# A change to a kernel

A Trainium2 kernel in raw Bass for eight cores. Each change is traced through the code before it is run; then its result is given, and at the end why.

## The inputs

From the reference program:

~~~python
D_MODEL = 1024
BATCH = 1
SEQ = 512
DEPTH = 2
N_MIXERS = 2
N_LAYERS_A = (DEPTH + N_MIXERS - 1) // N_MIXERS
N_LAYERS_B = DEPTH // N_MIXERS
D_FF = 2816
FFN_RESIDUAL_SCALE = 0.5
N_SUBLAYER_NORMS = 6
SGU_DIM = 2 * D_MODEL
SGU_GROUPS = 8
SGU_GROUP_DIM = SGU_DIM // SGU_GROUPS
CHUNK = 128
CONV_DIM = D_MODEL
CONV_WIDTH = 31
EPS = 1e-6
kernel_name = "hybrid_sgu_conformer_conv_macaron"
_drawn_inputs = setup_inputs
def setup_inputs(seed: int = 0) -> dict:
    key = jax.random.key(seed)
    ks = jax.random.split(key, 18)
    f32 = jnp.float32
    nrm = lambda k, shape, scale: (jax.random.normal(k, shape, f32) * scale).astype(f32)
    x = jax.random.normal(ks[0], (BATCH, SEQ, D_MODEL), f32)
    norm_g = 1.0 + nrm(ks[1], (DEPTH, N_SUBLAYER_NORMS, D_MODEL), 0.05)
    ff_w_gate = nrm(ks[2], (DEPTH, 2, D_MODEL, D_FF), D_MODEL ** -0.5)
    ff_w_up = nrm(ks[3], (DEPTH, 2, D_MODEL, D_FF), D_MODEL ** -0.5)
    ff_w_down = nrm(ks[4], (DEPTH, 2, D_FF, D_MODEL), D_FF ** -0.5)
    sgu_w_in = nrm(ks[5], (N_LAYERS_A, D_MODEL, 2 * SGU_DIM), D_MODEL ** -0.5)
    sgu_ln_g = 1.0 + nrm(ks[6], (N_LAYERS_A, SGU_DIM), 0.05)
    sgu_ln_b = nrm(ks[7], (N_LAYERS_A, SGU_DIM), 0.02)
    sgu_w_spatial = nrm(ks[8], (N_LAYERS_A, SGU_GROUPS, CHUNK, CHUNK), CHUNK ** -0.5)
    sgu_b_spatial = 1.0 + nrm(ks[9], (N_LAYERS_A, SGU_GROUPS, CHUNK), 0.1)
    sgu_w_out = nrm(ks[10], (N_LAYERS_A, SGU_DIM, D_MODEL), SGU_DIM ** -0.5)
    conv_w_pw1 = nrm(ks[11], (N_LAYERS_B, D_MODEL, 2 * CONV_DIM), D_MODEL ** -0.5)
    conv_w_dw = nrm(ks[12], (N_LAYERS_B, CONV_WIDTH, CONV_DIM), CONV_WIDTH ** -0.5)
    conv_b_dw = nrm(ks[13], (N_LAYERS_B, CONV_DIM), 0.02)
    conv_ln_g = 1.0 + nrm(ks[14], (N_LAYERS_B, CONV_DIM), 0.05)
    conv_ln_b = nrm(ks[15], (N_LAYERS_B, CONV_DIM), 0.02)
    conv_w_pw2 = nrm(ks[16], (N_LAYERS_B, CONV_DIM, D_MODEL), CONV_DIM ** -0.5)
    return {
        "x": x, "norm_g": norm_g,
        "ff_w_gate": ff_w_gate, "ff_w_up": ff_w_up, "ff_w_down": ff_w_down,
        "sgu_w_in": sgu_w_in, "sgu_ln_g": sgu_ln_g, "sgu_ln_b": sgu_ln_b,
        "sgu_w_spatial": sgu_w_spatial, "sgu_b_spatial": sgu_b_spatial, "sgu_w_out": sgu_w_out,
        "conv_w_pw1": conv_w_pw1, "conv_w_dw": conv_w_dw, "conv_b_dw": conv_b_dw,
        "conv_ln_g": conv_ln_g, "conv_ln_b": conv_ln_b, "conv_w_pw2": conv_w_pw2,
    }
def setup_inputs(seed=0):
    import zlib
    import numpy as np
    out = dict(_drawn_inputs(seed))
    spreads = {}
    factors = {'sgu_ln_b': 6.467, 'conv_ln_b': 5.229}
    for name, (base, spread) in spreads.items():
        noise = np.random.default_rng([zlib.crc32(name.encode()), seed]).standard_normal(out[name].shape)
        drawn = base * np.exp(spread * noise) if base else spread * noise
        out[name] = __import__('jax').numpy.asarray(drawn.astype(out[name].dtype))
    for name, factor in factors.items():
        out[name] = (out[name] * factor).astype(out[name].dtype)
    return out
~~~

## The kernel

This version passes the check below. Parts that the changes do not touch are left out, as marked.

~~~python
from contextlib import ExitStack
import numpy as np
import concourse.bass as bass
from concourse import mybir
F32 = mybir.dt.float32
F32R = mybir.dt.float32r
ACT = mybir.ActivationFunctionType
ALU = mybir.AluOpType
P = 128
CORES = 8
SEQ = 512
D_MODEL = 1024
KT = D_MODEL // P
# ... lines 14 to 17 left out
GROUPS = 8
GD = SGU_DIM // GROUPS
CHUNK = 128
TAPS = 31
EPS = 1e-6
N_NORMS = 12
OWN = SEQ // CORES
BEFORE = 32
MID = BEFORE + OWN
SLOTS = 192
BAND = 32
STRIPS = P // BAND
M, L = (0, 1, 2), (1, 2)
X = (4, 5)
XS = slice(BAND * X[0], BAND * (X[-1] + 1))
WIDE = 512
SLABS = 4
PIECE = SLABS * WIDE
HALF = WIDE // 2
Y_WIDE = D_MODEL // STRIPS
# ... lines 38 to 40 left out
QUARTER = HALF // STRIPS
TAIL = TAIL_STEPS * QUARTER
KIND, SUPERS, OUT_BANDS, OUT_CHUNKS, PRE, POST = range(6)
SUBS = [("ffn", [(n, X) for n in FFN_SUPERS], X, (3, 4, 4), 0, 1),
# ... lines 45 to 68 left out
        at = slot_of(piece)
# ... lines 70 to 95 left out
def bands_of(phase):
    if phase[0] == "in":
        return SUBS[phase[1]][SUPERS][phase[2]][1]
    return M if phase[0] == "mix" else SUBS[phase[1]][OUT_BANDS]
# ... lines 100 to 110 left out
PRE_UNITS = [["w", *X], ["w", *X, *M]] + [list(sub[SUPERS][0][1]) for sub in SUBS[2:]]
def pairs(units):
    return [tuple(units[n:n + 2]) for n in range(0, len(units), 2)]
def turn_pairs(q, n):
    steps, bands = SUBS[q][SUPERS][n]
    return (pairs([("w", s) for s in steps]) if q == 0 else []) + pairs(bands)
def turns():
    found = []
    for q, sub in enumerate(SUBS):
        found.append(("stat", q))
        if sub[KIND] == "ffn":
            found += [("turn", q, n, pair) for n in range(len(sub[SUPERS])) for pair in turn_pairs(q, n)]
            found += [("rows",)] if q == 0 else []
# ... lines 124 to 142 stand in the diff
O_DW_B = O_NORM + N_NORMS * KT
O_CLN_G = O_DW_B + KT
O_CLN_B = O_CLN_G + KT
O_DW = O_CLN_B + KT
N_PARAM = O_DW + KT * TAPS
class Signal:
    def __init__(self, sem, events):
        self.sem, self.events = sem, list(events)
        self.count = {e: i + 1 for i, e in enumerate(self.events)}
        self.raised = 0
    def at(self, event):
        return self.sem, self.count[event]
    def now(self, event):
        assert self.events[self.raised] == event, (self.events[self.raised], event)
        self.raised += 1
        return self.sem
def build_trunk(nc, x_in, params, spatial, causal, sgu_gain_shift, sgu_bias, weights, out):
    with ExitStack() as ctx:
# ... lines 161 to 165 left out
        def sb(name, shape, dt=F32, at=None):
            n = 4 * int(np.prod(shape[1:]))
            return nc.alloc_sbuf_tensor_at(name, shape, dt, offset=region(n) if at is None else at)
        x_fm = sb("x_fm", [P, KT, SLOTS])
        xs = sb("xs", [P, KT, SLOTS])
        sq = sb("sq", [P, KT, SLOTS])
        add_x = sb("add_x", [P, KT, BAND])
        parts_at = region(4 * 2 * KT * P)
        x_hi = sb("x_hi", [P, KT, P], F32R, at=parts_at)
        x_lo = sb("x_lo", [P, KT, P], F32R, at=parts_at + 4 * KT * P)
# ... lines 176 to 182 stand in the diff
        h_fm = sb("h_fm", [P, FT, MID], at=mid_at)
        v = sb("v", [P, STRIPS, WIDE], at=mid_at)
        v_x = sb("v_x", [P, len(X), WIDE], at=mid_at + 4 * STRIPS * WIDE)
        u = sb("u", [P, 3, WIDE], at=mid_at + 4 * 6 * WIDE)
        gated = sb("gated", [P, 3, WIDE], at=mid_at + 4 * 9 * WIDE)
        g_fm = sb("g_fm", [P, ST, MID], at=mid_at + 4 * 12 * WIDE)
        conv_in = sb("conv_in", [P, KT, MID], at=mid_at)
        conv_y = sb("conv_y", [P, KT, OWN], at=mid_at + 4 * KT * MID)
        conv_sq = sb("conv_sq", [P, KT, OWN], at=mid_at + 4 * KT * (MID + OWN))
        z_fm = sb("z_fm", [P, KT, OWN], at=mid_at + 4 * KT * (MID + 2 * OWN))
        taps_at = mid_at + 4 * KT * (MID + 3 * OWN)
# ... lines 194 to 199 stand in the diff
        h_at = region(4 * 6 * HALF)
        h = sb("h", [P, 6, HALF], at=h_at)
        y = sb("y", [P, 3, Y_WIDE], at=h_at)
        y_w = sb("y_w", [P, D_MODEL], at=h_at + 4 * 2 * Y_WIDE)
        w_mix = sb("w_mix", [P, GROUPS, MID])
        mask = sb("mask", [P, MID])
        w_mix_x = sb("w_mix_x", [P, STRIPS, len(X), 2, BAND])
        w_spatial_x = sb("w_spatial_x", [P, len(X), 2, BAND])
        mask_x = sb("mask_x", [P, len(X), BAND])
# ... lines 209 to 216 left out
        ones = sb("ones", [P, P])
        same_token = sb("same_token", [P, BAND])
        par = sb("par", [P, N_PARAM])
        eps = sb("eps", [P, 1])
# ... lines 221 to 245 left out
        bank = [ctx.enter_context(nc.psum_tensor(f"bank{i}", [P, WIDE], F32)) for i in range(8)]
        gains = par[:, O_NORM:O_DW_B].rearrange("p (n k) -> p n k", k=KT)
        dw_b = par[:, O_DW_B:O_CLN_G].rearrange("p (k o) -> p k o", o=1)
        cln_g, cln_b = par[:, O_CLN_G:O_CLN_B], par[:, O_CLN_B:O_DW]
        dw = par[:, O_DW:N_PARAM].rearrange("p (k j) -> p k j", j=TAPS)
        def col(c):
            return slice(c, c + 1)
        def strip(g):
            return slice(BAND * g, BAND * (g + 1))
        def tokens(band, n=1):
            return slice(BAND * band, BAND * (band + n))
        def gain_row(row):
            return gains[:, row, :].rearrange("p (k o) -> p k o", o=1).broadcast_to([P, KT, BAND])
# ... lines 259 to 264 left out
        def turn_bank(use):
            return bank[TURN_BANKS[TURNS.index(use) % 2]]
# ... lines 267 to 270 left out
        def turns_of(q, n):
            return [use for use in TURNS if use[0:3] == ("turn", q, n)]
        def out_operand(q, kt, band):
            if q == 1:
                return g_fm[:, kt, tokens(band)]
            if q == 4:
                return z_fm[:, kt, tokens(band - 1)]
            return h_x[:, kt, tokens(band - X[0])] if q == 0 else h_fm[:, kt, tokens(band)]
        def sem(name):
            return ctx.enter_context(nc.semaphore(name))
        is_kind = lambda q, kind: SUBS[q][KIND] == kind
# ... lines 282 to 287 left out
        const_ready = Signal(sem("const_ready"), ["eps", "four_eps", "ones", "zero", "ident", "w_mix_x"])
        masked = Signal(sem("masked"), ["whole"] + [(g, n) for g in range(STRIPS) for n in range(len(X))])
        squared = Signal(sem("squared"), [(0, w) for w in (0, 1, "four", "two", "one")]
                         + [(q, unit, w) for q in range(1, len(SUBS)) for unit in (["w"] if q == 1 else []) + list(SUBS[q - 1][OUT_BANDS])
                            for w in ("eight", "four", "two", "one")])
        hi_done = Signal(sem("hi_done"), [(p, j) for p in FIRST_PIECES for j in range(SLABS)] + SPLIT[len(FIRST_PIECES):])
        x_hi_done = Signal(sem("x_hi_done"), [(q, k) for q in range(2) for k in range(KT)])
        h_hi_done = Signal(sem("h_hi_done"), [t for t in TURNS if t[0:2] == ("turn", 0) and t[3] != X])
# ... lines 296 to 307 stand in the diff
        xs_first = Signal(sem("xs_first"), range(KT))
        h_lo_done = Signal(sem("h_lo_done"), h_hi_done.events)
        w_step = Signal(sem("w_step"), [("stats", 0), ("stats", 1), "mv", "ms", "inv"] + [("x", k) for k in range(KT)] + ["xs"])
        rows_kept = Signal(sem("rows_kept"), ["rows"])
        made = Signal(sem("made"), [e for e in in_units if not is_kind(e[0][1], "sgu")])
        pre_scaled = Signal(sem("pre_scaled"), range(len(SUBS)))
        y_step = Signal(sem("y_step"), [(q, band, w) for q, band in out_bands for w in ("stats", "mv", "ms")])
        post_scaled = Signal(sem("post_scaled"), out_bands)
        x_step = Signal(sem("x_step"), [(q, band, w) for q, band in out_bands
                                        for w in ("gain", "x") + (("xs",) if q < LAST else ())])
        v_step = Signal(sem("v_step"), [("stats", s) for s in range(STRIPS)] + ["mv"] + [(band, w) for band in X for w in ("stats", "mv")]
                        + ["inv"] + [("norm", s) for s in range(STRIPS)] + ["mean", "off", "square", "var", "x_inv"]
                        + [(band, "norm") for band in X])
        shifted = Signal(sem("shifted"), [(band, n) for band in M for n in range(2)])
        u_step = Signal(sem("u_step"), [(band, w) for band in M for w in ("gain", "shift")])
# ... lines 323 to 329 stand in the diff
        turn_done = Signal(sem("turn_done"), [t for t in TURNS if t != ("taps",)])
        mixed = Signal(sem("mixed"), M)
        w_turned = Signal(sem("w_turned"), range(2))
        y_moment = Signal(sem("y_moment"), out_bands)
        y_turned = Signal(sem("y_turned"), out_bands)
        tap_added = Signal(sem("tap_added"), SUM_ORDER)
        def raw(piece):
            return w_raw[:, slot_of(piece)]
        def raw_quarters(q, half, j, g):
            slot = slot_of(("in", q, FFN_SUPERS[-1][0], half))
# ... lines 340 to 344 left out
        def gate_or_up(phase, band, o):
            if not is_tail(phase) or band not in bands_of(phase):
                return sums(phase, band)[:, o * HALF:(o + 1) * HALF]
            return sums(phase, band)[:, 0:2 * TAIL].rearrange("p (s o c) -> p s o c", s=TAIL_STEPS, o=2)[:, :, o, :]
        def gated_part(of, phase, band):
            if not is_tail(phase) or band not in bands_of(phase):
                return of
            return of[:, 0:TAIL].rearrange("p (s c) -> p s c", s=TAIL_STEPS)
# ... lines 353 to 364 left out
        def emptied(phase, band):
# ... lines 366 to 373 left out
            return func_done.at((phase, band)) if is_kind(phase[1], "sgu") else made.at((phase, band))
        def turn_emptied(use):
            if use[0] == "stat":
                return rooted.at(("pre", use[1]))
            if use[0] == "moment":
                return rooted.at(("vx",)) if use[1] else v_step.at("mean")
            if use[0] == "rows":
                return rows_kept.at("rows")
# ... lines 382 to 390 stand in the diff
        def _(sp):
            for n, piece in enumerate(PIECES):
                if n < 2:
                    tiles = slice(n * SLABS, (n + 1) * SLABS)
                    sp.dma_start(x_fm[:, tiles, :], x_in[:, tiles, :]).then_inc(x_loaded[n], 16)
                before = SLOT_USERS[piece][0]
# ... lines 397 to 401 left out
                if n == SGU_TABLES_AFTER:
                    sp.dma_start(w_mix[:], spatial[:, 0]).then_inc(sgu_loaded, 16)
                    sp.dma_start(mask[:], causal[:, 0]).then_inc(sgu_loaded, 16)
                    for g in range(STRIPS):
                        for i, b in enumerate(X):
                            rows = strip(b % STRIPS)
                            sp.dma_start(w_spatial_x[strip(g), i], spatial[rows, 1, 2 * g:2 * g + 2, 0:BAND]).then_inc(sgu_loaded, 16)
                            sp.dma_start(mask_x[strip(g), i], causal[rows, 1, 0:BAND]).then_inc(sgu_loaded, 16)
                        for b in M:
                            sp.dma_start(s_bias[strip(g), b], sgu_bias[strip(b), 2 * g:2 * g + 2]).then_inc(sgu_loaded, 16)
                        columns = slice(g * WIDE, (g + 1) * WIDE)
                        sp.dma_start(sgu_gain[strip(g)], sgu_gain_shift[0, columns].partition_broadcast(BAND)).then_inc(sgu_loaded, 16)
                        sp.dma_start(sgu_shift[strip(g)], sgu_gain_shift[1, columns].partition_broadcast(BAND)).then_inc(sgu_loaded, 16)
            for band in L:
                sp.wait_ge(*x_step.at((LAST, band, "x")))
                sp.dma_start(out[:, :, tokens(band - 1)], x_fm[:, :, tokens(band)]).then_inc(out_stored, 16)
            sp.wait_ge(out_stored, 16 * len(L))
        SGU_DMAS = 2 + STRIPS * (2 * len(X) + len(M) + 2)
        @block.gpsimd
        def _(pool):
            pool.memset(eps[:], EPS).then_inc(const_ready.now("eps"), 1)
            pool.memset(four_eps[:], 4 * EPS).then_inc(const_ready.now("four_eps"), 1)
            pool.memset(ones[:], 1.0).then_inc(const_ready.now("ones"), 1)
# ... lines 425 to 429 left out
            def squares_first():
                for n in range(2):
                    tiles = slice(n * SLABS, (n + 1) * SLABS)
# ... lines 433 to 435 left out
                    pool.tensor_tensor(sq[:, tiles], x_fm[:, tiles], x_fm[:, tiles], ALU.mult).then_inc(squared.now((0, n)), 1)
                for n, before, word in ((4, 1, "four"), (2, "four", "two"), (1, "two", "one")):
                    pool.wait_ge(*squared.at((0, before)))
                    pool.tensor_tensor(sq[:, 0:n], sq[:, 0:n], sq[:, n:2 * n], ALU.add).then_inc(squared.now((0, word)), 1)
            def squares(q, unit):
                at = slice(0, P) if unit == "w" else tokens(unit)
                pool.wait_ge(*(x_lo_done.at((1, KT - 1)) if unit == "w" else x_step.at((q - 1, unit, "x"))))
                pool.wait_ge(*turn_done.at(("stat", q - 1)))
                pool.tensor_tensor(sq[:, :, at], x_fm[:, :, at], x_fm[:, :, at], ALU.mult).then_inc(squared.now((q, unit, "eight")), 1)
                for n, before, word in ((4, "eight", "four"), (2, "four", "two"), (1, "two", "one")):
                    pool.wait_ge(*squared.at((q, unit, before)))
                    pool.tensor_tensor(sq[:, 0:n, at], sq[:, 0:n, at], sq[:, n:2 * n, at], ALU.add).then_inc(squared.now((q, unit, word)), 1)
# ... lines 448 to 451 left out
            whole = mask[:].rearrange("p (o t) -> p o t", o=1).broadcast_to([P, GROUPS, MID])
            pool.tensor_tensor(w_mix[:], w_mix[:], whole, ALU.mult).then_inc(masked.now("whole"), 1)
            pool.wait_ge(*masked.at("whole"))
            for g in range(STRIPS):
                for i in range(len(X)):
                    part = mask_x[strip(g), i:i + 1, :].broadcast_to([BAND, 2, BAND])
                    pool.tensor_tensor(w_mix_x[strip(g), g, i], w_spatial_x[strip(g), i], part, ALU.mult).then_inc(masked.now((g, i)), 1)
# ... lines 459 to 463 left out
        def _(act):
            act.dma_start(par[:], params).then_inc(par_loaded, 16)
            act.preload_act_table(ACT.Sqrt)
            def pre_root_of(q):
                act.wait_ge(*turn_done.at(("stat", q)))
                n = len(PRE_UNITS[q])
                act.activation(pre_root[:, 0:n], turn_bank(("stat", q))[:, 0:n], ACT.Sqrt, scale=1.0 / D_MODEL,
                               bias=eps[:]).then_inc(rooted.now(("pre", q)), 1)
            def function(phase, unit):
# ... lines 473 to 476 left out
                scale = pre_inv[:, pre_column(q, unit)]
# ... lines 478 to 488 left out
                act.activation(gated_part(gate[:, i % 2, :], phase, unit), gate_or_up(phase, unit, 0), func,
                               scale=scale).then_inc(func_done.now((phase, unit)), 1)
            def copy_turn(use):
                _, q, n, pair = use
# ... lines 493 to 523 left out
            def first_ffn():
# ... lines 525 to 551 left out
                act.activation(w_root[:], w_ms[:], ACT.Sqrt, scale=4.0, bias=four_eps[:]).then_inc(rooted.now(("post", 0, "w")), 1)
                act.wait_ge(*w_step.at("inv"))
                for n in range(2):
                    act.activation(y_w[:, n * WIDE:(n + 1) * WIDE], sums(("out", 0), ("y", n))[:], ACT.Copy,
                                   scale=w_inv[:]).then_inc(y_w_scaled.now(n), 1)
# ... lines 557 to 562 left out
            def output(q):
                ffn = is_kind(q, "ffn")
                phase = ("out", q)
                bands = SUBS[q][OUT_BANDS]
                def root(band):
                    act.wait_ge(*y_moment.at((q, band)))
                    act.activation(post_root[:, col(bands.index(band))], square_root_column(phase, band), ACT.Sqrt,
                                   scale=1.0 if ffn else 1.0 / STRIPS, bias=four_eps[:] if ffn else eps[:]).then_inc(rooted.now(("post", q, band)), 1)
                def scaled(band):
                    pos = bands.index(band)
                    act.wait_ge(*post_scaled.at((q, band)))
                    act.activation(y[:, pos, :], sums(phase, band)[:, 0:Y_WIDE], ACT.Copy,
                                   scale=post_inv[:, col(pos)]).then_inc(y_scaled.now((q, band)), 1)
                if q == LAST:
                    for step in (root, scaled):
# ... lines 578 to 580 left out
                for band in bands:
                    root(band)
                    scaled(band)
                    if q == 0:
                        hi(PLACE["in", 1, X.index(band), 0] + STRIPS - 1)
            def scaled_taps():
                act.wait_ge(*turn_copied.at(("turn", 4, 0, pairs(M)[-1])))
                for n, j in enumerate(ACT_TAPS):
                    if n >= TAP_SLOTS:
                        act.wait_ge(*tap_added.at(ACT_TAPS[n - TAP_SLOTS]))
                    for k in range(KT):
                        ins = act.activation(tap_act[:, n % TAP_SLOTS, k, :], conv_in[:, k, CONV_AT + j:CONV_AT + j + OWN], ACT.Copy,
                                             scale=dw[:, k, j:j + 1])
                    ins.then_inc(act_tap.now(j), 1)
# ... lines 595 to 597 left out
            for q, sub in enumerate(SUBS):
# ... lines 599 to 602 left out
                if is_kind(q, "sgu"):
# ... lines 604 to 606 left out
                act.preload_act_table({"ffn": ACT.Silu, "sgu": ACT.Gelu_apprx_tanh, "conv": ACT.Sigmoid}[sub[KIND]])
                for n, (steps, bands) in enumerate(sub[SUPERS]):
                    if is_kind(q, "sgu") and n == 1:
                        act.preload_act_table(ACT.Sqrt)
                        act.wait_ge(*v_step.at("mv"))
                        act.activation(v_root[:], v_mv[:, 1:2], ACT.Sqrt, bias=eps[:]).then_inc(rooted.now(("v",)), 1)
                        act.wait_ge(*turn_done.at(("moment", 1)))
                        act.activation(vx_root[:], turn_bank(("moment", 1))[:, 0:len(X)], ACT.Sqrt, scale=1.0 / STRIPS,
                                       bias=eps[:]).then_inc(rooted.now(("vx",)), 1)
                        act.preload_act_table(ACT.Gelu_apprx_tanh)
                    for unit in units_of(("in", q, n)):
                        function(("in", q, n), unit)
                    for use in turns_of(q, n):
                        copy_turn(use)
# ... lines 621 to 636 stand in the diff
        def _(dve):
            def pre_inverse(q):
                n = len(PRE_UNITS[q])
                dve.wait_ge(*rooted.at(("pre", q)))
                dve.reciprocal(pre_inv[:, 0:n], pre_root[:, 0:n]).then_inc(pre_scaled.now(q), 1)
            def gate_product(phase, unit):
                i = in_units.index((phase, unit))
                if h_turn_before(i) is not None:
                    dve.wait_ge(*turn_done.at(h_turn_before(i)))
                dve.wait_ge(*func_done.at((phase, unit)))
                dve.scalar_tensor_tensor(out=gated_part(h[:, i % 6, :], phase, unit), in0=gate_or_up(phase, unit, 1),
                                         scalar=pre_inv[:, pre_column(phase[1], unit)], in1=gated_part(gate[:, i % 2, :], phase, unit),
                                         op0=ALU.mult, op1=ALU.mult).then_inc(made.now((phase, unit)), 1)
            def h_turn_before(i):
                if i < 6 or is_kind(in_units[i - 6][0][1], "sgu"):
# ... lines 652 to 664 left out
            def x_lo_of(q, k):
                dve.wait_ge(*x_hi_done.at((q, k)))
                dve.scalar_tensor_tensor(out=x_lo[:, k, :], in0=x_fm[:, k, 0:P], scalar=gains[:, SUBS[q][PRE], k:k + 1],
                                         in1=x_hi[:, k, :].bitcast(F32), op0=ALU.mult, op1=ALU.subtract).then_inc(x_lo_done.now((q, k)), 1)
            def h_lo_after(n, i, rest=False):
                uses = [use for use in turns_of(0, n) if use in h_lo_done.count]
                for use in uses[i:] if rest else uses[i:i + 1]:
                    first, many = 2 * use[3][0][1], 2 * len(use[3])
                    src = turn_bank(use)[:].rearrange("p (k i) -> p k i", i=P)[:, 0:many, :]
# ... lines 674 to 676 left out
            def first_ffn():
# ... lines 678 to 681 left out
                for k in range(KT):
# ... lines 683 to 686 left out
                    dve.tensor_scalar(xs[:, k, XS], x_fm[:, k, XS], gains[:, SUBS[0][PRE], k:k + 1], None, ALU.mult).then_inc(xs_first.now(k), 1)
# ... lines 688 to 702 left out
                for j in range(N_OUT[0] - 1):
                    lo(PLACE["out", 0, j] + PARTS_AT)
                    h_lo_after(len(SUBS[0][SUPERS]) - 1, j)
                    if j == ROWS_AFTER:
                        dve.wait_ge(*turn_done.at(("rows",)))
                        dve.tensor_copy(rowsum[:], turn_bank(("rows",))[:, 0:6].rearrange("p (b n) -> p b n", n=2)).then_inc(rows_kept.now("rows"), 1)
            def whole_output():
# ... lines 710 to 715 left out
                dve.scalar_tensor_tensor(out=w_ms[:], in0=w_mv[:, 0:1], scalar=w_mv[:, 0:1], in1=w_mv[:, 1:2],
                                         op0=ALU.mult, op1=ALU.add).then_inc(w_step.now("ms"), 1)
                dve.wait_ge(*rooted.at(("post", 0, "w")))
                dve.reciprocal(w_inv[:], w_root[:]).then_inc(w_step.now("inv"), 1)
# ... lines 720 to 754 left out
            def new_x(q, band):
# ... lines 756 to 763 left out
                if q < LAST:
                    dve.wait_ge(*x_step.at((q, band, "x")))
                    dve.tensor_tensor(xs[:, :, at], x_fm[:, :, at], gain_row(SUBS[q + 1][PRE]), ALU.mult).then_inc(x_step.now((q, band, "xs")), 1)
# ... lines 767 to 789 left out
            def v_moments():
# ... lines 791 to 800 left out
                dve.wait_ge(*rooted.at(("v",)))
                dve.reciprocal(v_inv[:], v_root[:]).then_inc(v_step.now("inv"), 1)
                dve.wait_ge(*v_step.at("inv"))
                for s in range(STRIPS):
                    dve.tensor_scalar(v[:, s, :], v[:, s, :], v_mv[:, 0:1], v_inv[:], ALU.subtract, ALU.mult).then_inc(v_step.now(("norm", s)), 1)
                dve.wait_ge(*turn_done.at(("moment", 0)))
                dve.tensor_scalar(vx_mean[:], turn_bank(("moment", 0))[:, 0:len(X)], 1.0 / STRIPS, None, ALU.mult).then_inc(v_step.now("mean"), 1)
                dve.wait_ge(*v_step.at("mean"))
                dve.tensor_tensor(vx_off[:], vx_mv[:, :, 0], vx_mean[:], ALU.subtract).then_inc(v_step.now("off"), 1)
                dve.wait_ge(*v_step.at("off"))
                dve.tensor_tensor(vx_off[:], vx_off[:], vx_off[:], ALU.mult).then_inc(v_step.now("square"), 1)
                dve.wait_ge(*v_step.at("square"))
                dve.tensor_tensor(vx_mv[:, :, 1], vx_mv[:, :, 1], vx_off[:], ALU.add).then_inc(v_step.now("var"), 1)
                shifts(0)
                dve.wait_ge(*rooted.at(("vx",)))
                dve.reciprocal(vx_inv[:], vx_root[:]).then_inc(v_step.now("x_inv"), 1)
                dve.wait_ge(*v_step.at("x_inv"))
                for i, band in enumerate(X):
                    dve.tensor_scalar(v_x[:, i, :], v_x[:, i, :], vx_mean[:, col(i)], vx_inv[:, col(i)], ALU.subtract,
                                      ALU.mult).then_inc(v_step.now((band, "norm")), 1)
            def shifts(band):
                dve.wait_ge(*rows_kept.at("rows"))
                dve.wait_ge(*parts_used.at(SPLIT[-1]))
                for n in range(2):
                    at = slice(n * GD, (n + 1) * GD)
                    dve.tensor_scalar(u_shift[:, band, at], sgu_shift[:, at], rowsum[:, band, n:n + 1], s_bias[:, band, n:n + 1], ALU.mult,
                                      ALU.add).then_inc(shifted.now((band, n)), 1)
            def scaled_u(band):
                dve.wait_ge(*func_done.at((("in", 1, 1), band)))
                dve.tensor_tensor(gated[:, band, :], u[:, band, :], sgu_gain[:], ALU.mult).then_inc(u_step.now((band, "gain")), 1)
                dve.wait_ge(*shifted.at((band, 1)))
                dve.tensor_tensor(u[:, band, :], u[:, band, :], u_shift[:, band, :], ALU.mult).then_inc(u_step.now((band, "shift")), 1)
            def gating(band):
                dve.wait_ge(*mixed.at(band))
                dve.wait_ge(*u_step.at((band, "gain")))
                dve.tensor_tensor(gated[:, band, :], sums(("mix", 1), band)[:], gated[:, band, :], ALU.mult).then_inc(mix_step.now((band, "mul")), 1)
                dve.wait_ge(*u_step.at((band, "shift")))
                dve.wait_ge(*mix_step.at((band, "mul")))
                dve.tensor_tensor(gated[:, band, :], gated[:, band, :], u[:, band, :], ALU.add).then_inc(mix_step.now((band, "add")), 1)
            def convolution():
                for pair in pairs(M):
                    dve.wait_ge(*turn_copied.at(("turn", 4, 0, pair)))
                taken = 0
                for n, j in enumerate(OWN_TAPS):
                    dve.tensor_tensor(tap_own[:, n % 2], conv_in[:, :, CONV_AT + j:CONV_AT + j + OWN], tap_weight(j),
                                      ALU.mult).then_inc(own_tap.now((j, "mul")), 1)
                    taken = tap_products(taken, 1)
                    dve.wait_ge(*own_tap.at((j, "mul")))
                    if n:
                        dve.wait_ge(*own_tap.at((OWN_TAPS[n - 1], "add")))
                    before = conv_y[:] if n else dw_b.broadcast_to([P, KT, OWN])
                    dve.tensor_tensor(conv_y[:], tap_own[:, n % 2], before, ALU.add).then_inc(own_tap.now((j, "add")), 1)
                    taken = tap_products(taken, 1)
# ... lines 854 to 871 stand in the diff
                    j = DVE_TAPS[i]
                    if i >= TAP_SLOTS:
                        dve.wait_ge(*tap_added.at(DVE_TAPS[i - TAP_SLOTS]))
                    dve.tensor_tensor(tap_dve[:, i % TAP_SLOTS], conv_in[:, :, CONV_AT + j:CONV_AT + j + OWN], tap_weight(j),
                                      ALU.mult).then_inc(dve_tap.now(j), 1)
                return last
            dve.wait_ge(*const_ready.at("ident"))
            dve.tensor_reduce(same_token[:], ident[:].rearrange("p (g i) -> p i g", g=STRIPS), mybir.AxisListType.X,
                              ALU.add).then_inc(token_ready.now("same"), 1)
# ... lines 881 to 883 left out
            for q, sub in enumerate(SUBS):
# ... lines 885 to 887 left out
                if is_kind(q, "sgu"):
                    dve.wait_ge(sgu_loaded, 16 * SGU_DMAS)
                    v_moments()
                    for band in M[1:]:
                        shifts(band)
                    for band in M:
                        scaled_u(band)
                    for band in M:
# ... lines 896 to 900 left out
                if is_kind(q, "conv"):
# ... lines 902 to 904 left out
        def _(pe):
            def wait_turn_bank(use):
                n = TURNS.index(use)
                if n >= len(TURN_BANKS):
                    pe.wait_ge(*turn_emptied(TURNS[n - len(TURN_BANKS)]))
# ... lines 910 to 913 left out
            def in_tile(q, n, half, j, band):
# ... lines 915 to 924 left out
                for g, s in enumerate(steps):
# ... lines 926 to 930 left out
                    ins = pe.matmul(sums(phase, band)[strip(g), :], xs[:, k, tokens(band)], raw(piece)[:, j * WIDE:(j + 1) * WIDE],
                                    start=(k == 0), stop=(k == KT - 1))
                    if last and j == SLABS - 1:
                        ins.then_inc(used.now(piece), 1)
                for g in range(STRIPS if is_tail(phase) else 0):
                    ins = pe.matmul(sums(phase, band)[strip(g), 0:2 * TAIL], xs[:, k, tokens(band)], raw_quarters(q, half, j, g),
                                    start=(k == 0), stop=(k == KT - 1))
                if is_tail(phase) and last and j == SLABS - 1:
                    ins.then_inc(used.now(("in", q, steps[0], half)), TAIL_STEPS)
                    for s in steps[1:]:
                        used.now(("in", q, s, half))
                if k == KT - 1 and not last:
                    ins.then_inc(filled.now((phase, band)), 1)
# ... lines 944 to 947 left out
            def whole_tile(q, n, half, j, s):
# ... lines 949 to 958 left out
                ins = three_products(sums(phase, unit)[:], x_hi[:, k, :], x_lo[:, k, :], w_part(w_hi, piece)[:, at], w_part(w_lo, piece)[:, at],
# ... lines 960 to 962 left out
            def whole_out(j):
# ... lines 964 to 970 left out
                for kk in range(2):
                    kt = 2 * j + kk
                    for n in range(2):
                        at = slice(kk * D_MODEL + n * WIDE, kk * D_MODEL + (n + 1) * WIDE)
                        ins = three_products(sums(("out", 0), ("y", n))[:], h_hi[:, kt, :], h_lo[:, kt, :], w_part(w_hi, piece)[:, at],
                                             w_part(w_lo, piece)[:, at], kt == 0, kt == 2 * N_OUT[0] - 1)
                ins.then_inc(parts_used.now(piece), 1)
            def whole_back(n):
                pe.wait_ge(*y_w_scaled.at(n))
                wait_sums(("out", 0), ("back", n))
                for m in range(SLABS):
                    at = n * WIDE + m * P
                    ins = pe.transpose(sums(("out", 0), ("back", n))[:, m * P:(m + 1) * P], y_w[:, at:at + P], ident[:])
                ins.then_inc(w_turned.now(n), 1)
            def row_sums():
# ... lines 986 to 988 left out
                for to in M:
                    for n in range(2):
                        ins = mix_products(turn_bank(use), to, n, slice(2 * to + n, 2 * to + n + 1), True)
                ins.then_inc(turn_done.now(use), 1)
            def mix_products(into, to, n, at, of_ones):
                for g in range(STRIPS):
                    of = ones[:, 0:1] if of_ones else v[:, g, n * GD:(n + 1) * GD]
                    ins = pe.matmul(into[strip(g), at], w_mix[:, 2 * g + n, tokens(to)], of, start=True, stop=(to != 0))
                for i in range(len(X) if to == 0 else 0):
                    of = ones[:, 0:1] if of_ones else v_x[:, i, n * GD:(n + 1) * GD]
                    for g in range(STRIPS):
                        ins = pe.matmul(into[strip(g), at], w_mix_x[:, g, i, n, :], of, start=False, stop=(i == len(X) - 1))
                return ins
            def stat(q):
                use = ("stat", q)
                wait_turn_bank(use)
                for pos, unit in enumerate(PRE_UNITS[q]):
                    if q:
                        pe.wait_ge(*squared.at((q, "w" if q == 1 and unit in M else unit, "one")))
                    elif pos == 0:
                        pe.wait_ge(*squared.at((0, "one")))
                    if unit == "w":
                        pe.matmul(turn_bank(use)[:, col(pos)], sq[:, 0, 0:P], ones[:, 0:1], start=True, stop=True)
                        continue
                    for g in range(STRIPS):
                        ins = pe.matmul(turn_bank(use)[strip(g), col(pos)], sq[:, 0, tokens(unit)], ones[:, 0:1], start=True, stop=True)
                ins.then_inc(turn_done.now(use), 1)
            def turn(use):
                _, q, n, pair = use
                wait_turn_bank(use)
                if is_kind(q, "sgu"):
                    pe.wait_ge(*mix_step.at((pair[0], "add")))
                    to = turn_bank(use)[:].rearrange("p (g m i) -> p m g i", g=STRIPS, i=BAND)
                    for m in range(STRIPS):
                        ins = pe.transpose(to[:, m], gated[:, pair[0], m * P:(m + 1) * P], ident[:])
                    ins.then_inc(turn_done.now(use), 1)
                    return
                phase = ("in", q, n)
                tail_to = turn_bank(use)[:].rearrange("p (t s n) -> p t s n", t=2, n=2 * BAND)
                to = turn_bank(use)[:].rearrange("p (t g m i) -> p t m g i", t=2, g=STRIPS, i=BAND)
                for t, band in enumerate(pair):
                    pe.wait_ge(*made.at((phase, band)))
                    of = h[:, in_units.index((phase, band)) % 6, :]
                    if band not in bands_of(phase):
                        for m in range(2):
                            at = slice((2 * t + m) * P, (2 * t + m + 1) * P)
                            ins = pe.transpose(turn_bank(use)[:, at], of[:, m * P:(m + 1) * P], ident[:])
                        continue
                    if is_tail(phase):
                        strips_of = ident[:].rearrange("p (a b i) -> p b a i", a=2, b=2)
                        for s in range(TAIL_STEPS):
                            for b in range(2):
                                ins = pe.matmul(tail_to[b * QUARTER:(b + 1) * QUARTER, t, s], of[:, s * QUARTER:(s + 1) * QUARTER],
                                                strips_of[:, b], start=True, stop=True)
                        continue
                    for m in range(2):
                        ins = pe.transpose(to[:, t, m], of[:, m * P:(m + 1) * P], ident[:])
                ins.then_inc(turn_done.now(use), 1)
            def out_tiles(q, j, band):
# ... lines 1048 to 1053 left out
                for kk in range(2):
                    kt = 2 * j + kk
                    for g in range(STRIPS):
                        at = kk * D_MODEL + g * Y_WIDE
                        ins = pe.matmul(sums(phase, band)[strip(g), 0:Y_WIDE], out_operand(q, kt, band), raw(piece)[:, at:at + Y_WIDE],
                                        start=(kt == 0), stop=(kt == 2 * N_OUT[q] - 1))
                if band == bands[-1]:
                    ins.then_inc(used.now(piece), 1)
                elif j == N_OUT[q] - 1:
                    ins.then_inc(filled.now((phase, band)), 1)
            def wait_operand(q, j, band):
                if is_kind(q, "ffn"):
                    n = next(n for n, (steps, _) in enumerate(SUBS[q][SUPERS]) if j in steps)
                    pair = next(pair for pair in turn_pairs(q, n) if band in pair)
                    pe.wait_ge(*turn_copied.at(("turn", q, n, pair)))
# ... lines 1069 to 1075 stand in the diff
                for g in range(STRIPS):
                    ins = pe.matmul(square_root_column(("out", q), band)[strip(g)], same_token[:], y_ms[:, col(pos)], start=True, stop=True)
                ins.then_inc(y_moment.now((q, band)), 1)
            def turn_back(q, band):
                pe.wait_ge(*y_scaled.at((q, band)))
                pos = SUBS[q][OUT_BANDS].index(band)
                to = turned_y(("out", q), band).rearrange("p (g m i) -> p m g i", g=STRIPS, i=BAND)
                for m in range(2):
                    ins = pe.transpose(to[:, m], y[:, pos, m * P:(m + 1) * P], ident[:])
                ins.then_inc(y_turned.now((q, band)), 1)
            def v_moment(n):
                use = ("moment", n)
                wait_turn_bank(use)
                pe.wait_ge(*v_step.at("var" if n else (X[-1], "mv")))
                for g in range(STRIPS):
                    ins = pe.matmul(turn_bank(use)[strip(g), 0:len(X)], same_token[:], vx_mv[:, :, n], start=True, stop=True)
                ins.then_inc(turn_done.now(use), 1)
            def mix(to):
# ... lines 1094 to 1098 left out
                for n in range(2):
                    ins = mix_products(sums(("mix", 1), to), to, n, slice(n * GD, (n + 1) * GD), False)
                ins.then_inc(mixed.now(to), 1)
            def add_taps():
                wait_turn_bank(("taps",))
                for n, j in enumerate(SUM_ORDER):
                    made_by, slots, of = (act_tap, tap_act, ACT_TAPS) if j in ACT_TAPS else (dve_tap, tap_dve, DVE_TAPS)
                    pe.wait_ge(*made_by.at(j))
# ... lines 1107 to 1119 stand in the diff
                    for j in range(SLABS):
                        in_tile(q, n, half, j, band)
                        if j == 1 and pos == 0:
                            middle()
                    after(pos)
            def out_chunk(q, pieces, middle, after):
# ... lines 1126 to 1133 left out
            def one_of(uses, pos):
                if pos < len(uses):
                    turn(uses[pos])
# ... lines 1137 to 1257 left out
        before, earlier = own[0] - BEFORE + np.arange(BEFORE), np.arange(chunk * CHUNK, own[0] - BEFORE)
    elif chunk:
        before, earlier = own[0] - BEFORE + np.arange(BEFORE), np.arange((chunk - 1) * CHUNK, own[0] - BEFORE)
    else:
        before, earlier = np.full(BEFORE, -1), np.arange(0)
# ... lines 1263 to 1272 left out
def kernel(x, norm_g, ff_w_gate, ff_w_up, ff_w_down, sgu_w_in, sgu_ln_g, sgu_ln_b, sgu_w_spatial, sgu_b_spatial,
# ... lines 1274 to 1296 left out
    for core in range(CORES):
# ... lines 1298 to 1301 left out
        to, of = slots[None, :MID], slots[:, None]
# ... lines 1303 to 1308 left out
        bias = np.zeros((MID, GROUPS), b_spatial.dtype)
        mid_there = there[:MID]
        bias[mid_there] = b_spatial[:, slots[:MID][mid_there] % CHUNK].T
# ... lines 1312 to 1322 left out
~~~

## The check

Each version is built for the chip and then run in the instruction-level simulator with its race detector on. The run must end, and the outputs must be finite and agree with the reference within bounds. A version can fail by a data race, a semaphore race, a deadlock, NaN or inf, wrong values, a read of memory that it has not written, or a refusal by the build. The simulator fills memory that was never written with NaN and refuses most reads of bytes that still belong to an earlier tile. The race detector takes semaphore waits and drains, with what follows from them, as order. Queue order serves between TensorE's matmuls and transposes, except in the row-tile case below; on another engine it does not order a compute instruction's write after an earlier compute instruction's read, whatever the distance. It also counts as data races, when nothing orders them, two engines on one PSUM bank and 32-partition quadrant, reads included; two matmuls from different row tiles of one tiling mode into one bank and quadrant; and two Pool instructions in which different Q7 cores both read or both write the same 16 partitions, the cores being counted from each operand's start partition. A wait on an engine's compute instruction covers its earlier compute instructions. Most reads of SBUF or PSUM bytes last written under another tensor's name are refused, padding included.

## Change 1, to the kernel above

~~~diff
--- before.py
+++ after.py
@@ -124,19 +124,18 @@
         elif sub[KIND] == "sgu":
             found += [("moment", 0), ("moment", 1)] + [("turn", q, 1, (band,)) for band in M]
         else:
-            found += [("turn", q, 0, pair) for pair in pairs(M)] + [("taps",), ("channels", 0), ("channels", 1)]
+            found += [("turn", q, 0, pair) for pair in pairs(M)] + [("taps",)] + [("channels", n, b) for n in range(2) for b in range(len(L))]
     return found
 TURNS = turns()
 TURN_BANKS = (6, 7)
-DVE_TAPS, ACT_TAPS, OWN_TAPS = range(0, 14), range(14, 22), range(22, TAPS)
+DVE_TAPS, ACT_TAPS, OWN_TAPS = range(0, 10), range(10, 20), range(20, TAPS)
 TAP_SLOTS = 4
 CONV_AT = BEFORE - (TAPS - 1)
 def sum_order():
     order, dve, act = [], list(DVE_TAPS), list(ACT_TAPS)
     while dve or act:
         order += [dve.pop(0)] if dve else []
-        if act and (len(order) % 3 == 2 or not dve):
-            order.append(act.pop(0))
+        order += [act.pop(0)] if act else []
     return order
 SUM_ORDER = sum_order()
 O_NORM = 0
@@ -176,7 +175,7 @@
         u_shift = sb("u_shift", [P, 3, WIDE], at=parts_at)
         tap_own = sb("tap_own", [P, 2, KT, OWN], at=parts_at)
         mid_at = region(4 * max(FT * (2 * P + 2 * BAND), (6 + 3 + 3) * WIDE + ST * MID,
-                                KT * (MID + 3 * OWN) + 2 * TAP_SLOTS * KT * OWN + 3 * OWN))
+                                KT * (MID + 3 * OWN) + 2 * TAP_SLOTS * KT * OWN + 4 * OWN))
         h_hi = sb("h_hi", [P, FT, P], F32R, at=mid_at)
         h_lo = sb("h_lo", [P, FT, P], F32R, at=mid_at + 4 * FT * P)
         h_x = sb("h_x", [P, FT, 2 * BAND], at=mid_at + 8 * FT * P)
@@ -194,6 +193,7 @@
         tap_dve = sb("tap_dve", [P, TAP_SLOTS, KT, OWN], at=taps_at)
         tap_act = sb("tap_act", [P, TAP_SLOTS, KT, OWN], at=taps_at + 4 * TAP_SLOTS * KT * OWN)
         ln_at = taps_at + 8 * TAP_SLOTS * KT * OWN
+        ln_sum = sb("ln_sum", [P, 2, OWN], at=ln_at + 8 * OWN)
         ln_root = sb("ln_root", [P, OWN], at=ln_at)
         ln_inv = sb("ln_inv", [P, OWN], at=ln_at + 4 * OWN)
         gate = sb("gate", [P, 2, HALF])
@@ -296,12 +296,12 @@
         func_done = Signal(sem("func_done"), in_units)
         turn_copied = Signal(sem("turn_copied"), [t for t in TURNS if t[0] == "turn" and t not in h_hi_done.count])
         rooted = Signal(sem("rooted"), [e for q in range(len(SUBS)) for e in [("pre", q)]
-                                        + ([("v",), ("vx",)] if is_kind(q, "sgu") else []) + ([("conv",)] if is_kind(q, "conv") else [])
+                                        + ([("v",), ("vx",)] if is_kind(q, "sgu") else []) + ([("conv", b) for b in range(len(L))] if is_kind(q, "conv") else [])
                                         + ([("post", q, "w")] if q == 0 else []) + [("post", q, band) for band in SUBS[q][OUT_BANDS]]])
         y_w_scaled = Signal(sem("y_w_scaled"), range(2))
         y_scaled = Signal(sem("y_scaled"), out_bands)
         act_tap = Signal(sem("act_tap"), ACT_TAPS)
-        conv_act = Signal(sem("conv_act"), ["squares"] + [("z", k) for k in range(KT)])
+        conv_act = Signal(sem("conv_act"), [("squares", b) for b in range(len(L))] + [("z", b, k) for b in range(len(L)) for k in range(KT)])
         token_ready = Signal(sem("token_ready"), ["same"])
         lo_done = Signal(sem("lo_done"), hi_done.events)
         x_lo_done = Signal(sem("x_lo_done"), x_hi_done.events)
@@ -323,7 +323,8 @@
         mix_step = Signal(sem("mix_step"), [(band, w) for band in M for w in ("mul", "add")])
         dve_tap = Signal(sem("dve_tap"), DVE_TAPS)
         own_tap = Signal(sem("own_tap"), [(j, w) for j in OWN_TAPS for w in ("mul", "add")])
-        conv_dve = Signal(sem("conv_dve"), ["sum", "centred", "inv", "scaled"])
+        conv_dve = Signal(sem("conv_dve"), [(w, b) for words in (["sum"], ["mean", "centred"], ["var"], ["inv", "scaled"])
+                                            for b in range(len(L)) for w in words])
         used = Signal(sem("used"), PIECES)
         parts_used = Signal(sem("parts_used"), SPLIT)
         filled = Signal(sem("filled"), [(phase, band) for phase in BASE for band in bands_of(phase)[:-1] if phase[0] != "mix"])
@@ -382,9 +383,9 @@
             if use in h_lo_done.count:
                 return h_lo_done.at(use)
             if use[0] == "taps":
-                return conv_dve.at("sum")
+                return conv_dve.at(("sum", len(L) - 1))
             if use[0] == "channels":
-                return conv_dve.at("centred") if use[1] == 0 else rooted.at(("conv",))
+                return conv_dve.at(("var" if use[1] else "mean", use[2]))
             return turn_copied.at(use)
         block = ctx.enter_context(nc.Block())
         @block.sync
@@ -621,16 +622,19 @@
                 if is_kind(q, "conv"):
                     scaled_taps()
                     act.preload_act_table(ACT.Sqrt)
-                    act.wait_ge(*conv_dve.at("centred"))
-                    act.activation(conv_sq[:], conv_y[:], ACT.Square).then_inc(conv_act.now("squares"), 1)
-                    act.wait_ge(*turn_done.at(("channels", 1)))
-                    act.activation(ln_root[:], turn_bank(("channels", 1))[:, 0:OWN], ACT.Sqrt, scale=1.0 / D_MODEL,
-                                   bias=eps[:]).then_inc(rooted.now(("conv",)), 1)
+                    for b in range(len(L)):
+                        act.wait_ge(*conv_dve.at(("centred", b)))
+                        act.activation(conv_sq[:, :, strip(b)], conv_y[:, :, strip(b)], ACT.Square).then_inc(conv_act.now(("squares", b)), 1)
+                    for b in range(len(L)):
+                        act.wait_ge(*conv_dve.at(("var", b)))
+                        act.activation(ln_root[:, strip(b)], ln_sum[:, 1, strip(b)], ACT.Sqrt, scale=1.0 / D_MODEL,
+                                       bias=eps[:]).then_inc(rooted.now(("conv", b)), 1)
                     act.preload_act_table(ACT.Silu)
-                    act.wait_ge(*conv_dve.at("scaled"))
-                    for k in range(KT):
-                        act.activation(z_fm[:, k, :], conv_y[:, k, :], ACT.Silu, scale=cln_g[:, k:k + 1],
-                                       bias=cln_b[:, k:k + 1]).then_inc(conv_act.now(("z", k)), 1)
+                    for b in range(len(L)):
+                        act.wait_ge(*conv_dve.at(("scaled", b)))
+                        for k in range(KT):
+                            act.activation(z_fm[:, k, strip(b)], conv_y[:, k, strip(b)], ACT.Silu, scale=cln_g[:, k:k + 1],
+                                           bias=cln_b[:, k:k + 1]).then_inc(conv_act.now(("z", b, k)), 1)
                 act.preload_act_table(ACT.Sqrt)
                 output(q)
         @block.vector
@@ -854,18 +858,28 @@
                 dve.wait_ge(*tap_added.at(SUM_ORDER[-1]))
                 dve.wait_ge(*own_tap.at((OWN_TAPS[-1], "add")))
                 summed = turn_bank(("taps",))[:].rearrange("p (k n) -> p k n", n=OWN)
-                dve.tensor_tensor(conv_y[:], summed, conv_y[:], ALU.add).then_inc(conv_dve.now("sum"), 1)
-                dve.wait_ge(*turn_done.at(("channels", 0)))
-                dve.scalar_tensor_tensor(out=conv_y[:], in0=on_tiles(turn_bank(("channels", 0))[:, 0:OWN]), scalar=-1.0 / D_MODEL, in1=conv_y[:],
-                                         op0=ALU.mult, op1=ALU.add).then_inc(conv_dve.now("centred"), 1)
-                dve.wait_ge(*rooted.at(("conv",)))
-                dve.reciprocal(ln_inv[:], ln_root[:]).then_inc(conv_dve.now("inv"), 1)
-                dve.wait_ge(*conv_dve.at("inv"))
-                dve.tensor_tensor(conv_y[:], conv_y[:], on_tiles(ln_inv[:]), ALU.mult).then_inc(conv_dve.now("scaled"), 1)
+                for b in range(len(L)):
+                    dve.tensor_tensor(conv_y[:, :, strip(b)], summed[:, :, strip(b)], conv_y[:, :, strip(b)], ALU.add).then_inc(conv_dve.now(("sum", b)), 1)
+                for b in range(len(L)):
+                    channel_sum(0, b, "mean")
+                    dve.wait_ge(*conv_dve.at(("mean", b)))
+                    dve.scalar_tensor_tensor(out=conv_y[:, :, strip(b)], in0=on_tiles(ln_sum[:, 0, strip(b)]), scalar=-1.0 / D_MODEL,
+                                             in1=conv_y[:, :, strip(b)], op0=ALU.mult, op1=ALU.add).then_inc(conv_dve.now(("centred", b)), 1)
+                for b in range(len(L)):
+                    channel_sum(1, b, "var")
+                for b in range(len(L)):
+                    dve.wait_ge(*rooted.at(("conv", b)))
+                    dve.reciprocal(ln_inv[:, strip(b)], ln_root[:, strip(b)]).then_inc(conv_dve.now(("inv", b)), 1)
+                    dve.wait_ge(*conv_dve.at(("inv", b)))
+                    dve.tensor_tensor(conv_y[:, :, strip(b)], conv_y[:, :, strip(b)], on_tiles(ln_inv[:, strip(b)]), ALU.mult).then_inc(conv_dve.now(("scaled", b)), 1)
+            def channel_sum(n, b, word):
+                dve.wait_ge(*turn_done.at(("channels", n, b)))
+                tiles = turn_bank(("channels", n, b))[:, 0:HALF].rearrange("p (k i) -> p i k", i=BAND)
+                dve.tensor_reduce(ln_sum[:, n, strip(b)], tiles, mybir.AxisListType.X, ALU.add).then_inc(conv_dve.now((word, b)), 1)
             def tap_weight(j):
                 return dw[:, :, j:j + 1].broadcast_to([P, KT, OWN])
             def on_tiles(ap):
-                return ap.rearrange("p (o n) -> p o n", o=1).broadcast_to([P, KT, OWN])
+                return ap.rearrange("p (o n) -> p o n", o=1).broadcast_to([P, KT, BAND])
             def tap_products(first, n):
                 last = min(first + n, len(DVE_TAPS))
                 for i in range(first, last):
@@ -1069,7 +1083,7 @@
                 elif is_kind(q, "sgu"):
                     pe.wait_ge(*turn_copied.at(("turn", q, 1, (band,))))
                 else:
-                    pe.wait_ge(*conv_act.at(("z", 2 * j + 1)))
+                    pe.wait_ge(*conv_act.at(("z", band - 1, 2 * j + 1)))
             def mean_square(q, band):
                 pe.wait_ge(*y_step.at((q, band, "ms")))
                 pos = SUBS[q][OUT_BANDS].index(band)
@@ -1107,13 +1121,12 @@
                     pe.matmul(turn_bank(("taps",))[:], ident[:], slots[:, of.index(j) % TAP_SLOTS].rearrange("p k n -> p (k n)"),
                               start=(n == 0), stop=(n == len(SUM_ORDER) - 1)).then_inc(tap_added.now(j), 1)
             def channel_sums(n):
-                use = ("channels", n)
-                wait_turn_bank(use)
-                pe.wait_ge(*(conv_act.at("squares") if n else conv_dve.at("sum")))
                 of = conv_sq if n else conv_y
-                for k in range(KT):
-                    ins = pe.matmul(turn_bank(use)[:, 0:OWN], ones[:], of[:, k, :], start=(k == 0), stop=(k == KT - 1))
-                ins.then_inc(turn_done.now(use), 1)
+                for b in range(len(L)):
+                    use = ("channels", n, b)
+                    wait_turn_bank(use)
+                    pe.wait_ge(*(conv_act.at(("squares", b)) if n else conv_dve.at(("sum", b))))
+                    pe.matmul(turn_bank(use)[:, 0:HALF], ones[:], of[:, :, strip(b)], start=True, stop=True).then_inc(turn_done.now(use), 1)
             def in_chunk(q, n, half, middle, after):
                 bands = SUBS[q][SUPERS][n][1]
                 for pos, band in enumerate(bands):
~~~

### Trace

1. The hunks in order.
   - `turns()`: two `channels` uses become four, `("channels", n, b)`. Tap ranges become 10/10/11 and `sum_order` alternates.
   - `mid_at` size: `3 * OWN` becomes `4 * OWN`.
   - New tensor `ln_sum` [P, 2, 64].
   - Signals `rooted`, `conv_act` and `conv_dve` get per-band events; `turn_emptied` follows.
   - ACT: squares, roots and z per band.
   - DVE: sum, centre and scale per band, new `channel_sum` with `tensor_reduce`, `on_tiles` broadcast to BAND.
   - PE: `wait_operand` on `("z", band - 1, 2j + 1)`; `channel_sums` does one 256-column matmul per band.

2. Space. In words, KT*(MID+3*OWN) = 8*288 = 2304, taps 2*4*8*64 = 4096, plus 4*64 = 256, total 6656. The second candidate is 12*512 + 16*96 = 7680, and the first, with FT = 22, is 22*320 = 7040. The maximum stays 7680, so the region does not grow. `ln_root` holds words 6400–6463 and `ln_inv` 6464–6527. `ln_sum` at `ln_at + 8 * OWN` holds 6528–6655. No overlap with the taps or the two neighbours.

3. Do older tenants of words 6528–6655 matter? `h_x` (5632–7039) belongs to sublayer 0 and `g_fm` (6144–7679) to the SGU sublayer. Both are read by PE output matmuls whose results DVE later needs for x, long before the convolution. `h_fm` for the other FFNs ends at word 2112. `ln_sum[:, n, strip(b)]` is written by `channel_sum` under its own name before either read. Closed.

4. Taps. `SUM_ORDER` is 0, 10, 1, 11, ..., 9, 19: 20 events. DVE's loop takes two products per own tap: trip 0 makes taps 0 and 1, trip 1 taps 2 and 3, trip 2 taps 4 and 5, trip 4 taps 8 and 9. Eleven trips suffice. The union 0–9, 10–19, 20–30 covers 31 taps.

5. Can the slot waits close a cycle? DVE tap 4 waits for `tap_added` of 0, which needs only `dve_tap` 0. DVE tap 5 waits for 1, which stands third in the order and also needs ACT tap 10, which ACT makes without a slot wait. ACT tap 14 waits for 10, needing DVE tap 0. Last: DVE tap 9 waits for 5 (count 11), needing ACT taps 10–14 and DVE taps 0–5, all earlier in their queues. ACT tap 19 waits for 15 (count 12), with the same needs plus tap 15. No cycle.

6. Own taps. `tap_own[:, n % 2]` on trip n is rewritten after trip n-1 waited on `(OWN_TAPS[n-2], "add")`, so the write after read is ordered. The last add, tap 30, is awaited before the sums. Reading `CONV_AT + j` with j = 30 gives 32:96, inside MID = 96.

7. Event orders against emission.
   - `conv_dve`: the comprehension yields sum0, sum1, mean0, centred0, mean1, centred1, var0, var1, inv0, scaled0, inv1, scaled1. DVE emits exactly that.
   - `conv_act`: squares 0 and 1, then z(0,0..7), z(1,0..7). ACT emits that.
   - `rooted`: pre 4, conv 0, conv 1, post. ACT emits that.
   - `turn_done`: channels (0,0), (0,1), (1,0), (1,1), from calls with n = 0 and then 1. The call sites are left out, but the earlier events had the same order.

8. Turn banks. Call pair 0's bank A and pair 1's bank B. Then taps A, (0,0) B, (0,1) A, (1,0) B, (1,1) A, stat 5 B. The waits: (0,0) on pair 1's copy; (0,1) on sum1, the last read of the taps bank; (1,0) on mean0; (1,1) on mean1; stat 5 on var0; the next turn on var1. The Trainium skill's PSUM page makes any two engines on one bank and quadrant a collision. While DVE reads B for mean0, PE may write A for (0,1), a different bank. ACT no longer reads a turn bank for the root, as it takes `ln_sum` from SBUF. Closed.

9. Is the new matmul legal? The moving operand `of[:, :, strip(b)]` is [128, 8, 32], 256 columns, and the output `[:, 0:HALF]` is 256 fp32, under one bank. A 3-D moving operand into a 2-D output already occurs with `strips_of[:, b]` ([P, 2, 32]) into `tail_to[..., t, s]` of 64 columns. Each matmul is its own start and stop group, so no accumulation bits carry over.

10. The arithmetic. Column (k, i) holds the sum over partitions for tile k, token i. The reduce over "p i k" adds the eight tiles and gives [P, 32], equal on all partitions. That is the old accumulated sum in two parts. Scale -1/1024 centres, and 1/1024 before `Sqrt` gives the variance root. `on_tiles` turns [P, 32] into [P, 8, 32], matching each strip.

11. Is a DVE read stale? The vector page warns that program order does not make a same-engine read safe. `centred` waits on `("mean", b)`; that wait also covers both sums, earlier on DVE. `scaled` waits on `("inv", b)`. `inv` waits on `("conv", b)`, which ACT reaches after `var`, itself after both centrings. All read-after-write pairs have a wait.

12. Write after read on `conv_y`. Centred b overwrites strip b after `turn_done` of (0, b), so PE has read it. Centred 0 may run while PE reads strip 1 for (0,1), but strips are disjoint: elements 64k..64k+31 against 64k+32..64k+63. Scaled b overwrites after `rooted ("conv", b)`, which covers both ACT squares. No shared byte is unordered.

13. `conv_sq`: squares b writes strip b only, and PE (1, b) waits for that event. Squares 1 may overlap PE's read of strip 0, disjoint bytes. `ln_root` strip b is written by ACT and read by DVE after `rooted`.

14. Cross-engine cycle at the norm? PE (1,0) waits for mean0 and squares 0; squares 0 waits for centred 0. DVE's next wait is `turn_done` of (0,1), which PE issues before (1,0). DVE var0 waits for (1,0), then var1 for (1,1), which needs squares 1, emitted by ACT before its roots. ACT's root waits come after both squares; DVE's inverse follows. Acyclic.

15. z. ACT writes `z_fm[:, k, strip(b)]` after scaled b. PE reads `z_fm[:, kt, tokens(band - 1)]` for band 1 or 2 with kt = 2j, 2j+1, awaiting `("z", band - 1, 2j + 1)`; j = 3 gives k = 7. A later ACT z of band 2 touches other tokens. Closed.

16. Weighing. No failing place was found. The riskiest new access is the (0,1) matmul into the bank from which DVE reads the tap sums, closed by `return conv_dve.at(("sum", len(L) - 1))`. The next is the in-place centring beside PE's read, closed by the wait in `channel_sum`. Residual risk lies in left-out call sites. The forecast is a pass.

Verdict before the run: it passes the check (chance of passing: 92 in 100).

### Result

The version passed the check. It also gave the right result on a Trainium2 chip.

## Why change 1 passed

A near version failed with a data race:

~~~text
PsumBankConflict: PSUM bank conflict (core 0): DVE READ(bank7) and the earlier PE WRITE(bank7) both use PSUM bank 7, partitions 0-31, and nothing orders them: the earlier instruction is PE instruction #2782 and engine DVE is only synchronized with PE instructions through #2781.
Prior Instruction I-5314 :  PE Matmult wait:S[conv_dve]>=2 out=[dt.float32@bank7_set+256:[[512, 128], [1, 256]]] in=[dt.float32@conv_y_67_set+32:[[512, 128], [64, 8], [1, 32]], dt.float32@ones_91_set:[[128, 128], [1, 128]]] start_tensor_calc=True stop_tensor_calc=True tile_size=(128, 128) tile_position=(0, 0)  update:S[turn_done]++1
[cut]
~~~

From that version to this one (the hunks that bear on the fault; one other is left out):

~~~diff
--- before.py
+++ after.py
@@ -125,5 +125,5 @@
             found += [("moment", 0), ("moment", 1)] + [("turn", q, 1, (band,)) for band in M]
         else:
-            found += [("turn", q, 0, pair) for pair in pairs(M)] + [("taps",), ("channels", 0), ("channels", 1)]
+            found += [("turn", q, 0, pair) for pair in pairs(M)] + [("taps",)] + [("channels", n, b) for n in range(2) for b in range(len(L))]
     return found
 TURNS = turns()
@@ -387,5 +386,5 @@
                 return conv_dve.at(("sum", len(L) - 1))
             if use[0] == "channels":
-                return conv_dve.at(("var" if use[1] else "mean", len(L) - 1))
+                return conv_dve.at(("var" if use[1] else "mean", use[2]))
             return turn_copied.at(use)
         block = ctx.enter_context(nc.Block())
@@ -876,5 +875,5 @@
             def channel_sum(n, b, word):
                 dve.wait_ge(*turn_done.at(("channels", n, b)))
-                tiles = turn_bank(("channels", n))[:, b * HALF:(b + 1) * HALF].rearrange("p (k i) -> p i k", i=BAND)
+                tiles = turn_bank(("channels", n, b))[:, 0:HALF].rearrange("p (k i) -> p i k", i=BAND)
                 dve.tensor_reduce(ln_sum[:, n, strip(b)], tiles, mybir.AxisListType.X, ALU.add).then_inc(conv_dve.now((word, b)), 1)
             def tap_weight(j):
@@ -1123,11 +1122,10 @@
                               start=(n == 0), stop=(n == len(SUM_ORDER) - 1)).then_inc(tap_added.now(j), 1)
             def channel_sums(n):
-                use = ("channels", n)
-                wait_turn_bank(use)
                 of = conv_sq if n else conv_y
                 for b in range(len(L)):
+                    use = ("channels", n, b)
+                    wait_turn_bank(use)
                     pe.wait_ge(*(conv_act.at(("squares", b)) if n else conv_dve.at(("sum", b))))
-                    pe.matmul(turn_bank(use)[:, b * HALF:(b + 1) * HALF], ones[:], of[:, :, strip(b)], start=True,
-                              stop=True).then_inc(turn_done.now((*use, b)), 1)
+                    pe.matmul(turn_bank(use)[:, 0:HALF], ones[:], of[:, :, strip(b)], start=True, stop=True).then_inc(turn_done.now(use), 1)
             def in_chunk(q, n, half, middle, after):
                 bands = SUBS[q][SUPERS][n][1]
~~~

The easiest place to break is the mean pass. PE may run the band 1 channel matmul while DVE reduces band 0, because that matmul waits only for `conv_dve.at(("sum", b))`.

The near version put both halves in one bank, `turn_bank(use)[:, b * HALF:(b + 1) * HALF]`. The message shows it: PE instruction #2782 writes `bank7_set+256`, the second half, after `S[conv_dve]>=2`, which is `("sum", 1)`. DVE is synchronized only through #2781, likely the band 0 matmul. The cut message does not name the DVE read; it is likely the reduce for `("mean", 0)`. Disjoint columns do not help: the message, the check's text and the PSUM page all count bank and 32-partition quadrant.

Here `("channels", n, b)` is a turn of its own, and `TURN_BANKS[TURNS.index(use) % 2]` alternates. From the message's bank7, the four uses take banks 7, 6, 7, 6. Reuse is held by `return conv_dve.at(("var" if use[1] else "mean", use[2]))`: (1, 0) waits for mean 0 and (1, 1) for mean 1, while (0, 1) waits for the second sum, DVE's last read of the tap bank. So PE never writes a bank that DVE may still be reading.

The trace in hindsight. The forecast was right. Step 8 decided it: it listed the bank of each use and the wait before each reuse, including that DVE's band 0 read and PE's band 1 write use different banks, which is the pair the near version got wrong. Step 16 ranked the tap-sum bank first instead, but the mean pair was already closed. Steps 7 and 14 rest on the left-out call sites of `channel_sums` for their order; the pass settles that it is sound.

To carry over. When one PSUM result is split in two so that one engine can read the first part while PE writes the second, check that the parts lie in different banks, or that a wait separates them; disjoint columns of one bank and quadrant still conflict.
